# A change to a kernel

A Trainium2 kernel in raw Bass. Each change is traced through the code before it is run; then its result is given, and at the end why.

## The inputs

From the reference program:

~~~python
D_MODEL = 1024
BATCH = 1
SEQ = 256
DEPTH = 2
GRID_W = 64
CTX_LEN = 256
N_MIXERS = 2
EPS = 1e-6
N_MOD = 6
M_HEADS = 8
M_DK = 64
M_DV = 128
M_CHUNK = 64
M_CONV = 3
M_F_BIAS = 3.5
H_HEADS = 8
H_DK = 128
H_DV = 128
H_CHUNK = 32
FFN_HIDDEN = 2816
N_EXPERTS = 8
TOP_K = 2
EXPERT_HIDDEN = 2816
F32 = jnp.float32
kernel_name = 'hybrid_mlstm_hgrn2_moe_dit'
_drawn_inputs = setup_inputs
def setup_inputs(seed: int = 0) -> dict:
    key = jax.random.key(seed)
    keys = jax.random.split(key, 24)
    D = D_MODEL
    n_even = (DEPTH + 1) // 2
    n_odd = DEPTH // 2
    m_in = 2 * M_HEADS * M_DK + 2 * M_HEADS * M_DV + 4 * M_HEADS
    h_in = 3 * H_HEADS * H_DK + 2 * H_HEADS * H_DV
    def nrm(k, shape, scale):
        return jax.random.normal(k, shape, jnp.float32) * scale
    gate_offset = jnp.tile(jnp.array([0.0, M_F_BIAS, 0.0, M_F_BIAS], jnp.float32)[:, None], (1, M_HEADS))
    return {
        'x': nrm(keys[0], (BATCH, SEQ, D), 1.0),
        'c': nrm(keys[1], (BATCH, D), 1.0),
        'ctx': nrm(keys[2], (BATCH, CTX_LEN, D), 1.0),
        'c_ctx': nrm(keys[3], (D,), 1.0),
        'mod_w': nrm(keys[4], (DEPTH, D, N_MOD * D), 0.5 * D ** -0.5),
        'mod_b': nrm(keys[5], (DEPTH, N_MOD * D), 0.02),
        'norm_g': 1.0 + nrm(keys[6], (DEPTH, 4, D), 0.1),
        'm_w_in': nrm(keys[7], (n_even, D, m_in), D ** -0.5),
        'm_b_gate': gate_offset + nrm(keys[8], (n_even, 4, M_HEADS), 0.5),
        'm_w_conv': nrm(keys[9], (n_even, M_CONV, 2 * M_HEADS * M_DK), M_CONV ** -0.5),
        'm_g_head': 1.0 + nrm(keys[10], (n_even, M_HEADS * M_DV), 0.1),
        'm_w_out': nrm(keys[11], (n_even, M_HEADS * M_DV, D), (M_HEADS * M_DV) ** -0.5),
        'h_w_in': nrm(keys[12], (n_odd, D, h_in), D ** -0.5),
        'h_b_f': nrm(keys[13], (n_odd, 2, H_HEADS * H_DK), 0.1),
        'h_lb_raw': nrm(keys[14], (n_odd, 2, H_HEADS * H_DK), 1.0),
        'h_g_head': 1.0 + nrm(keys[15], (n_odd, H_HEADS * H_DV), 0.1),
        'h_w_out': nrm(keys[16], (n_odd, H_HEADS * H_DV, D), (H_HEADS * H_DV) ** -0.5),
        'f_w_gu': nrm(keys[17], (n_even, D, 2 * FFN_HIDDEN), D ** -0.5),
        'f_w_down': nrm(keys[18], (n_even, FFN_HIDDEN, D), FFN_HIDDEN ** -0.5),
        'e_w_router': nrm(keys[19], (n_odd, D, N_EXPERTS), D ** -0.5),
        'e_b_router': nrm(keys[20], (n_odd, N_EXPERTS), 0.01),
        'e_w_gu': nrm(keys[21], (n_odd, N_EXPERTS, D, 2 * EXPERT_HIDDEN), D ** -0.5),
        'e_w_down': nrm(keys[22], (n_odd, N_EXPERTS, EXPERT_HIDDEN, D), EXPERT_HIDDEN ** -0.5),
    }
def setup_inputs(seed=0):
    import zlib
    import numpy as np
    out = dict(_drawn_inputs(seed))
    spreads = {}
    factors = {'h_b_f': 2.876, 'e_b_router': 8.0}
    for name, (base, spread) in spreads.items():
        noise = np.random.default_rng([zlib.crc32(name.encode()), seed]).standard_normal(out[name].shape)
        drawn = base * np.exp(spread * noise) if base else spread * noise
        out[name] = jnp.asarray(drawn.astype(out[name].dtype))
    for name, factor in factors.items():
        out[name] = (out[name] * factor).astype(out[name].dtype)
    return out
~~~

## The kernel

This version passes the check below. Parts that the changes do not touch are left out, as marked.

~~~python
from contextlib import ExitStack
import concourse.bass as bass
from concourse import mybir
from concourse.alu_op_type import AluOpType as ALU
F32 = mybir.dt.float32
F32R = mybir.dt.float32r
I32 = mybir.dt.int32
U8 = mybir.dt.uint8
ACT = mybir.ActivationFunctionType
AX = mybir.AxisListType
P = 128
D = 1024
KD = D // P
CTX, LAT = 256, 256
T = CTX + LAT
NT = T // P
# ... lines 17 to 20 left out
DV = 128
# ... lines 22 to 29 left out
W_PIECE = KD * P
# ... lines 31 to 34 left out
RING = 2
SLOT = KD * HALF
# ... lines 37 to 62 left out
        self.count = [0] * RING
# ... lines 64 to 123 left out
class Background:
# ... lines 125 to 127 left out
    def __init__(self, k, sem):
        self.k, self.nc = k, k.nc
        self.loaded = [sem(f"bg_loaded{i}") for i in range(BG_RING)]
        self.used, self.summed, self.taken = sem("bg_used"), sem("bg_summed"), sem("bg_taken")
        self.bias_in, self.gain_in, self.cleared = sem("bg_bias_in"), sem("bg_gain_in"), sem("bg_cleared")
        self.first_op, self.first_step, self.gains_before = [0], [0], [0]
# ... lines 134 to 149 left out
    def load(self, sp, i):
        q, c = i // KD, i % KD
        layer, m = self.MODS[q]
        if c == 0:
            if q in self.CLEARED:
                sp.wait_ge(self.cleared, self.CLEARED[q])
            if q:
                sp.wait_ge(self.used, self.ops_through((q - 1) * KD))
            sp.dma_start(self.bias_rows[q][0:1, :], self.k.a["mod_b"][layer:layer + 1, m * D:(m + 1) * D]).then_inc(self.bias_in, 16)
        if i >= BG_RING:
            sp.wait_ge(self.used, self.ops_through(i - BG_RING))
        sp.dma_start(self.slot(i), self.k.a["mod_w"][layer, c * P:(c + 1) * P, m * D:(m + 1) * D]).then_inc(self.loaded[i % BG_RING], 16)
# ... lines 162 to 166 left out
    def op(self, dve, i, n):
# ... lines 168 to 172 left out
        if c == 0:
            if n == 0:
                dve.wait_ge(self.bias_in, 16 * (q + 1))
                if q in self.ACC_BEFORE:
                    dve.wait_ge(self.summed, self.first_step[self.ACC_BEFORE[q] + 1])
# ... lines 178 to 182 left out
    def item(self, dve, i):
        for n in range(len(self.streams(i // KD))):
            self.op(dve, i, n)
    def sum(self, pe, q, n, bank, taken):
        k, streams = self.k, self.streams(q)
        pe.wait_ge(self.used, self.first_op[q + 1])
        if taken:
            pe.wait_ge(self.taken, taken)
        if self.is_gate(q):
            j, half = streams[n // 2], n % 2
            last = self.nc.tensor.matmul(k.ps[:, bank, :], k.ones[:, :], self.acc[q][j][:, half * HALF:(half + 1) * HALF],
                                         start=True, stop=True)
        else:
            for j in streams:
                for c in range(KD):
                    last = self.nc.tensor.matmul(k.ps[:, bank, 2 * c + j:2 * c + j + 1], self.acc[q][j][:, c * P:(c + 1) * P],
                                                 k.ones[:, 0:1], start=True, stop=True)
        last.then_inc(self.summed, 1)
    def take(self, dve, q, n, bank):
        k, streams = self.k, self.streams(q)
        layer, m = self.MODS[q]
        dve.wait_ge(self.summed, self.first_step[q] + n + 1)
        if self.is_gate(q):
            dve.wait_ge(self.gain_in, 16 * self.gains_before[q + 1])
            j, half = streams[n // 2], n % 2
            gate = k.gate[:, m // 3, j, half * HALF:(half + 1) * HALF]
            self.nc.vector.tensor_tensor(gate, gate, k.ps[:, bank, :], ALU.mult).then_inc(self.taken, 1)
        else:
            j0, j1 = streams[0], streams[-1] + 1
            self.nc.vector.tensor_copy(k.mod_cols[:, m, :, j0:j1],
                                       k.ps[:, bank, 0:2 * KD].rearrange("p (c j) -> p c j", j=2)[:, :, j0:j1]).then_inc(self.taken, 1)
    def scale(self, dve, q):
        layer, m = self.MODS[q]
        dve.wait_ge(self.taken, self.first_step[q + 1])
        mod_scale(self.k, layer, m // 3)
class SideVector:
    def __init__(self, k, m):
# ... lines 220 to 222 left out
        self.added, self.summed, self.taken = k.sem("side_added"), k.sem("side_summed"), k.sem("side_taken")
# ... lines 224 to 232 left out
    def load(self, sp, c):
        if c >= 2:
            sp.wait_ge(self.scaled, 2 * (c - 1))
        sp.dma_start(self.slots[c % 2], self.k.a["mod_w"][0, c * P:(c + 1) * P, self.m * D:(self.m + 1) * D]).then_inc(self.loaded[c % 2], 16)
    def multiply(self, act, n):
# ... lines 238 to 242 left out
        self.nc.scalar.activation(self.product, self.slots[c % 2], ACT.Copy, scale=self.k.c_cols[:, c, j:j + 1]).then_inc(self.scaled, 1)
# ... lines 244 to 252 left out
    def sum(self, pe, bank):
        pe.wait_ge(self.added, 2 * KD)
        for j in range(2):
            for c in range(KD):
                last = self.nc.tensor.matmul(self.k.ps[:, bank, 2 * c + j:2 * c + j + 1], self.acc(j)[:, c * P:(c + 1) * P],
                                             self.k.ones[:, 0:1], start=True, stop=True)
        last.then_inc(self.summed, 1)
    def take(self, dve, bank):
        dve.wait_ge(self.summed, 1)
        self.nc.vector.tensor_copy(self.k.mod_cols[:, self.m, :, :],
                                   self.k.ps[:, bank, 0:2 * KD].rearrange("p (c j) -> p c j", j=2)).then_inc(self.taken, 1)
# ... lines 264 to 269 left out
def opening(k):
# ... lines 271 to 283 left out
    with nc.Block() as block:
        @block.sync
        def _(sp):
            def unit(n):
# ... lines 288 to 323 left out
        def _(act):
# ... lines 325 to 352 left out
            nc.scalar.activation(k.rms[:, 0:NT], k.ssq[:, 0:NT], ACT.Sqrt, bias=k.eps[:, 0:1], scale=1.0 / D).then_inc(root, 1)
# ... lines 354 to 363 left out
        def _(pe):
# ... lines 365 to 371 left out
            def turn_row(n):
                pe.wait_ge(row_copied, n + 1)
                for c in range(4):
                    at = (4 * n + c) * 2
# ... lines 376 to 448 left out
def norm_in(k, name, which, tiles, column_major=False, u_cols=None):
    u_cols = k.u_cols if u_cols is None else u_cols
# ... lines 451 to 453 left out
    t0, t1 = tiles[0], tiles[-1] + 1
# ... lines 455 to 462 left out
    with nc.Block() as block:
        @block.scalar
        def _(act):
# ... lines 466 to 468 left out
            act.wait_ge(squared, len(tiles))
            nc.scalar.activation(k.rms[:, t0:t1], k.ssq[:, t0:t1], ACT.Sqrt, bias=k.eps[:, 0:1],
                                 scale=1.0 / D).then_inc(root, 1)
            for c in range(1, KD, 2):
                act.wait_ge(turned, c + 1)
                for j in streams:
                    src, dst = views(c, j)
                    nc.scalar.activation(dst, src, ACT.Identity, bias=k.mod_cols[:, 3 * which, c, j:j + 1],
                                         scale=k.mod_scale[:, which, c, j:j + 1])
        @block.vector
        def _(dve):
            dve.wait_ge(root, 1)
            nc.vector.reciprocal(k.rstd[:, t0:t1], k.rms[:, t0:t1]).then_inc(recip, 1)
# ... lines 482 to 499 left out
def residual_scalar(k, act, r, tiles, copies, summed=None):
    nc = k.nc
    if copies:
        for n, i in enumerate(tiles):
            act.wait_ge(r.ready, r.ready_value(i, 0))
            nc.scalar.activation(k.tok[:, i, 0:HALF], k.ps[:, r.bank(i, 0), :], ACT.Copy).then_inc(r.copied_a, 1)
    for n, i in enumerate(tiles):
# ... lines 507 to 513 left out
        nc.scalar.activation(k.rms[:, i:i + 1], k.ssq[:, i:i + 1], ACT.Sqrt, bias=k.eps[:, 0:1],
                             scale=1.0 / D).then_inc(r.root, 1)
def residual_vector(k, dve, r, tiles, which, copies):
    nc = k.nc
    if copies:
        for n, i in enumerate(tiles):
            dve.wait_ge(r.ready, r.ready_value(i, 1))
            nc.vector.tensor_copy(k.tok[:, i, HALF:D], k.ps[:, r.bank(i, 1), :]).then_inc(r.copied_b, 1)
# ... lines 522 to 528 left out
def residual_sems(k, name, bank, ready_value):
    r = Names()
    r.bank, r.ready_value = bank, ready_value
# ... lines 532 to 534 left out
class TileTail:
    def __init__(self, k, name, gate, norm, banks, u, column_major, t0=0):
        self.k, self.nc, self.gate, self.norm, self.banks, self.u, self.column_major = k, k.nc, gate, norm, banks, u, column_major
# ... lines 538 to 540 left out
        self.links, self.t0 = 0, t0
# ... lines 542 to 545 left out
    def root_of_y(self, act, i, rest=None):
        k = self.k
        self.nc.scalar.activation(k.rms[:, i:i + 1], k.ssq[:, i:i + 1], ACT.Sqrt, bias=k.eps[:, 0:1] if rest is None else rest,
                                  scale=1.0 / D).then_inc(self.root, 1)
    def squares_of_resid(self, act, i):
        k = self.k
        act.wait_ge(self.added, i - self.t0 + 1)
        self.nc.scalar.activation(k.tok[:, i, :], k.resid[:, i, :], ACT.Square, accum_out=k.ssq2[:, i:i + 1]).then_inc(self.squared2, 1)
        act.wait_ge(self.squared2, i - self.t0 + 1)
        self.nc.scalar.activation(k.rms2[:, i:i + 1], k.ssq2[:, i:i + 1], ACT.Sqrt, bias=k.eps[:, 0:1], scale=1.0 / D).then_inc(self.root2, 1)
    def normalize(self, act, i):
        k = self.k
        act.wait_ge(self.recip2, i - self.t0 + 1)
        self.nc.scalar.activation(k.tok[:, i, :], k.resid[:, i, :], ACT.Copy, scale=k.rstd2[:, i:i + 1]).then_inc(self.normed, 1)
    def into_resid(self, dve, i, parts):
        k, nc = self.k, self.nc
        dve.wait_ge(self.root, i - self.t0 + 1)
# ... lines 563 to 572 left out
    def reciprocal(self, dve, i):
        k = self.k
        dve.wait_ge(self.root2, i - self.t0 + 1)
        self.nc.vector.reciprocal(k.rstd2[:, i:i + 1], k.rms2[:, i:i + 1]).then_inc(self.recip2, 1)
    def turn(self, pe, i):
        k = self.k
        pe.wait_ge(self.normed, i - self.t0 + 1)
# ... lines 580 to 589 left out
    def shifted_by_scalar(self, act, j):
        k = self.k
        act.wait_ge(self.turned, 2 * j + 2 - self.t0)
        for c in range(KD // 2, KD):
            src, dst = self.column(c, j)
            self.nc.scalar.activation(dst, src, ACT.Identity, bias=k.mod_cols[:, 3 * self.norm, c, j:j + 1],
                                      scale=k.mod_scale[:, self.norm, c, j:j + 1])
    def shifted_by_vector(self, dve, j):
        k = self.k
        dve.wait_ge(self.turned, 2 * j + 2 - self.t0)
# ... lines 600 to 603 left out
class Pieces:
    def __init__(self, k, name, u0, kinds, jobs, ready, high, low, u_raw=None, late=None):
        self.nc, self.s, self.u0, self.kinds, self.jobs, self.ready = k.nc, k.stream, u0, kinds, jobs, ready
        self.high, self.low, self.u_raw, self.late = high, low, u_raw, late or {}
# ... lines 608 to 610 left out
        self.count = 4 * len(kinds)
# ... lines 612 to 620 left out
    def parts(self, p):
        high, low = self.late[p] if p in self.late else (self.high[p % 2], self.low[p % 2])
        return self.view(high, p), self.view(low, p)
    def done(self, p):
        if self.by_rows(p) and p % 4 < 3:
            return self.rows_used, sum(self.by_rows(i) and i % 4 < 3 for i in range(p + 1))
        return self.ready, (self.jobs[p // 4][-1] if self.by_rows(p) else self.jobs[p // 4][p % 4]) + 1
    def split_high(self, act, p):
        if p >= self.count:
# ... lines 630 to 632 left out
        if p >= 2 and p not in self.late:
            act.wait_ge(*self.done(p - 2))
        self.nc.scalar.activation(self.parts(p)[0], self.raw(p), ACT.Copy).then_inc(self.high_done, 1)
    def split_low(self, dve, p):
        if p >= self.count:
# ... lines 638 to 641 left out
    def split_u_high(self, act):
        for c in range(KD):
            self.nc.scalar.activation(self.k.u_high[:, c, :], self.u_raw[:, c, :], ACT.Copy).then_inc(self.u_high_done, 1)
            if c in (1, 3):
                self.split_high(act, c // 2)
    def split_u_low(self, dve):
        for c in range(KD):
            dve.wait_ge(self.u_high_done, c + 1)
            self.nc.vector.tensor_tensor(self.k.u_low[:, c, :], self.u_raw[:, c, :], self.k.u_high[:, c, :].bitcast(F32),
# ... lines 651 to 653 left out
def mlstm_in(k):
# ... lines 655 to 659 left out
    units = 7
    jobs = [list(range(4 * u, 4 * u + 4)) for u in range(6)]
    w = Pieces(k, "m", u0 + 1, ["columns"] * 2 + ["rows"] * 2 + ["columns"] * 2, jobs, job_ready, k.m_parts_high, k.m_parts_low, k.u_raw)
# ... lines 663 to 670 stand in the diff
        def _(sp):
            bg.load_gain(sp, 0)
            for i in range(2):
                bg.load(sp, i)
            side.load(sp, 1)
            s.send(sp, u0 + 3)
            side.load_bias(sp)
            side.load(sp, 0)
            s.send(sp, u0 + 4)
            for c in (2, 3):
                side.load(sp, c)
            for r in range(5, 24):
                if r % 4 == 1:
                    s.send(sp, u0 + 4 + r // 4)
                if r in loads_at:
                    bg.load(sp, loads_at[r])
                if r in (6, 8, 10, 12):
                    side.load(sp, r // 2 + 1)
        @block.tensor
        def _(pe):
            s.arrived(pe, u0)
            w_gate = rows_of(4 * HEADS)(s.slot(u0))
            for c in range(KD):
                last = nc.tensor.matmul(k.ps[0:32, 0, :], w_gate[:, c, :], k.u_raw[:, c, :], start=(c == 0), stop=(c == KD - 1))
            last.then_inc(gates_ready, 1)
            def bank_free(r):
                if r >= 12:
                    pe.wait_ge(job_copied, r - 3)
                elif r >= 4:
# ... lines 700 to 730 left out
            for r in range(24):
                (rows_piece if w.by_rows(r) else columns_piece)(r)
                if r == 0:
                    pe.wait_ge(gates_copied, 2)
                    for g in range(2):
                        nc.tensor.matmul(k.ps[0:16, 6 + g, :], k.gate_sel[0:32, 2 * g, :], k.gates_f[0:32, :],
                                         start=True, stop=False)
# ... lines 738 to 747 stand in the diff
                    pe.wait_ge(scan_ready, 1)
                    for q, src in enumerate((k.scan_a, k.scan_a_rev, k.scan_e, k.scan_e_rev)):
                        for i in range(NT):
# ... lines 751 to 754 left out
        def _(act):
            def gates():
# ... lines 757 to 759 left out
                nc.scalar.activation(k.scan_t[0:16, :], k.scan_t[0:16, :], ACT.Exp, scale=-1.0).then_inc(act_own, 1)
                act.wait_ge(act_own, 2)
                nc.scalar.activation(k.scan_t[0:16, :], k.scan_t[0:16, :], ACT.Ln, bias=1.0).then_inc(scan_input, 1)
            def copy(r):
# ... lines 764 to 766 left out
                elif r < 16:
# ... lines 768 to 771 left out
                else:
# ... lines 773 to 775 left out
                    elif r == 20:
                        act.wait_ge(side.summed, 1)
                    nc.scalar.activation(k.o_cols[:, r - 16, :], k.ps[:, 1 + r % 4, :], ACT.Sigmoid).then_inc(job_copied, 1)
            w.split_u_high(act)
            for r in range(24):
# ... lines 781 to 783 left out
                elif r % 4 < 3:
# ... lines 785 to 793 left out
                if r == 15:
                    act.wait_ge(exp_ready, 1)
                    nc.scalar.activation(k.scan_e[0:16, :], k.scan_e[0:16, :], ACT.Exp, scale=-1.0).then_inc(act_own, 1)
# ... lines 797 to 802 left out
        def _(dve):
# ... lines 804 to 822 left out
            for r in range(8):
# ... lines 824 to 837 left out
                if r == 3:
                    scan()
                if r in items_at:
# ... lines 841 to 849 stand in the diff
            for dst, src in ((k.scan_a_rev, k.scan_a), (k.scan_m_rev, k.scan_m), (k.scan_e_rev, k.scan_e)):
                last = nc.vector.tensor_copy(dst[0:16, :].rearrange("p (s t) -> p s t", s=2),
                                             src[0:16, :].rearrange("p (s t) -> p s t", s=2)[:, :, ::-1])
# ... lines 853 to 861 stand in the diff
                nc.vector.tensor_copy(k.a_cols[:, :, 8 * d:8 * d + 8], c[:, 0, d, :, 8 * d:8 * d + 8])
                nc.vector.tensor_copy(k.e_cols[:, :, 8 * d:8 * d + 8], c[:, 1, d, :, 8 * d:8 * d + 8])
SEEN = {0: [(0, 4), (1, 4), (2, 4), (3, 4)], 1: [(0, 4), (0, 4), (2, 3), (2, 4)]}
# ... lines 865 to 871 left out
def mlstm_heads(k):
# ... lines 873 to 882 left out
    with nc.Block() as block:
        @block.tensor
        def _(pe):
            def scores(h):
# ... lines 887 to 889 left out
                for j in range(NT):
                    bank, col = score_cols(j)
                    t0 = 0 if j < 2 else 256
                    last = nc.tensor.matmul(k.ps[:, bank, col + t0:col + T], k.qk[base:base + 64, 4 + h // 2, j * P:(j + 1) * P],
                                            k.qk[base:base + 64, h // 2, t0:T], start=True, stop=True)
# ... lines 895 to 904 left out
            def values(n):
# ... lines 906 to 909 left out
                for i in range(NT):
                    js = SOURCES[d][i]
                    for m, j in enumerate(js):
# ... lines 913 to 919 left out
            for n in range(turns):
                if n % 2 == 0 and n:
                    scores(n // 2)
                    spread_m(n)
# ... lines 924 to 931 stand in the diff
            def squares_of(h):
                act.wait_ge(added, h + 1)
                if h >= 2:
                    act.wait_ge(squares, NT * (h - 1))
                for i in range(NT):
                    at = ((h % 2) * NT + i) * DV
                    nc.scalar.activation(k.junk[:, at:at + DV], k.tok[:, i, h * DV:(h + 1) * DV], ACT.Square,
                                         accum_out=k.head_sum[:, i * HEADS + h:i * HEADS + h + 1]).then_inc(squares, 1)
            nc.scalar.activation(k.m_pick[0:16, :], k.ident[0:16, 0:16], ACT.Copy).then_inc(m_split, 1)
            for d, src in enumerate((k.scan_m, k.scan_m_rev)):
                act.wait_ge(m_split, 2 * d + 1)
                nc.scalar.activation(k.m_high[0:16, d, :], src[0:16, :], ACT.Copy).then_inc(m_split, 1)
            for n in range(turns):
# ... lines 945 to 948 left out
                for j in range(NT):
                    t0, t1 = (x * P for x in SEEN[d][j])
                    if n:
                        act.wait_ge(probs, 4 * (n - 1) + j + 1)
                    nc.scalar.activation(decay[:, j, t0:t1], k.ps[:, 3 + d, t0:t1], ACT.Exp, scale=-1.0,
# ... lines 954 to 957 left out
            nc.scalar.activation(sums, sums, ACT.Sqrt, bias=k.eps[:, 0:1], scale=1.0 / DV).then_inc(rooted, 1)
        @block.vector
        def _(dve):
            chain = Chain(dve, own)
            for d, src in enumerate((k.scan_m, k.scan_m_rev)):
                dve.wait_ge(m_split, 2 * d + 2)
                nc.vector.tensor_tensor(k.m_low[0:16, d, :], src[0:16, :], k.m_high[0:16, d, :].bitcast(F32), ALU.subtract).then_inc(m_split, 1)
            def weigh(n):
# ... lines 966 to 969 left out
                for j in range(NT):
                    t0, t1 = (x * P for x in SEEN[d][j])
                    bank, col = score_cols(j)
                    dve.wait_ge(weighed, 4 * n + j + 1)
                    nc.vector.scalar_tensor_tensor(out=prob[:, n % 2, j, t0:t1], in0=k.ps[:, bank, col + t0:col + t1],
                                                   scalar=SHIFT, in1=decay[:, j, t0:t1], op0=ALU.mult,
# ... lines 976 to 987 left out
                nc.vector.tensor_tensor(part[:, d, :].rearrange("p (i c) -> p i c", i=NT), out[:, :, 0:DV],
                                        den.unsqueeze(2).to_broadcast([P, NT, DV]), ALU.mult).then_inc(summed, 1)
            for n in range(turns):
# ... lines 991 to 1000 stand in the diff
            chain.link(nc.vector.reciprocal(sums, sums))
            for i in range(NT):
                scale_heads(k, nc.vector, i, i, 0, HEADS - 1)
        @block.gpsimd
        def _(pool):
# ... lines 1006 to 1010 left out
            for n in range(turns):
                d = n % 2
                pool.wait_ge(probs, 4 * n + 4)
                flat = k.u_area[:, d * NT * T:(d + 1) * NT * T]
                diag = bass.AP(flat.tensor, flat.offset, [list(flat.ap[0]), [T + P, NT], [1, P]])
                sign = 1 if d == 0 else -1
                pool.affine_select(out=diag, in_=diag, compare_op=ALU.is_ge, fill=0.0, base=0,
                                   pattern=[[0, NT], [sign, P]], channel_multiplier=-sign).then_inc(masked, 1)
# ... lines 1019 to 1025 stand in the diff
    squared, rooted, normed = k.sem(name + "_hsq"), k.sem(name + "_hroot"), k.sem(name + "_hnormed")
# ... lines 1027 to 1033 stand in the diff
    sums_of = lambda n: k.head_sum[:, n * HEADS:(n + 1) * HEADS]
    split_behind = (0, 2, 5, 7)
    h_cols = k.big[:, 0:KD * T].rearrange("p (c t) -> p c t", c=KD)
# ... lines 1037 to 1043 stand in the diff
                load_expert_unit(k, sp, 0, 0)
                sp.wait_ge(w.low_done, 8)
                load_expert_unit(k, sp, 0, 1)
                load_expert_unit(k, sp, 0, 2)
        @block.scalar
        def _(act):
            if heads_scaled:
                h = HEADS - 1
                for i in tiles:
# ... lines 1053 to 1056 left out
                nc.scalar.activation(sums, sums, ACT.Sqrt, bias=k.eps[:, 0:1], scale=1.0 / DV).then_inc(rooted, 1)
            else:
                for n, i in enumerate(tiles):
                    nc.scalar.activation(k.sq[:, n, :], k.tok[:, i, :], ACT.Square).then_inc(squared, 1)
                for n in range(n_t):
                    act.wait_ge(own, n + 1)
                    nc.scalar.activation(sums_of(n), sums_of(n), ACT.Sqrt, bias=k.eps[:, 0:1], scale=1.0 / DV).then_inc(rooted, 1)
            for h in range(HEADS):
                act.wait_ge(cols_copied, h + 1)
                nc.scalar.activation(k.u_high[:, h, col0:col0 + width], h_cols[:, h, col0:col0 + width], ACT.Copy).then_inc(w.u_high_done, 1)
                if h in split_behind:
                    w.split_high(act, split_behind.index(h))
            for p in range(len(split_behind), w.count):
                w.split_high(act, p)
            for n, i in enumerate(tiles):
# ... lines 1072 to 1076 left out
            rest = k.ssq_b[:, t0:t0 + n_t]
            nc.scalar.activation(rest, rest, ACT.Identity, bias=k.eps[:, 0:1], scale=1.0 / D).then_inc(rest_ready, 1)
            act.wait_ge(rest_ready, 1)
            def squares_of_y(i):
                n = i - t0
# ... lines 1082 to 1087 left out
            squares_of_y(t0)
            for i in tiles[1:]:
# ... lines 1090 to 1094 left out
            tail.squares_of_resid(act, tiles[-1])
            tail.normalize(act, tiles[-1])
            tail.shifted_by_scalar(act, 1)
        @block.vector
        def _(dve):
# ... lines 1100 to 1111 left out
            if not heads_scaled:
# ... lines 1113 to 1116 left out
                for n, i in enumerate(tiles):
# ... lines 1118 to 1121 left out
            for h in range(HEADS):
                dve.wait_ge(turned, h + 1)
                src, gate, dst = k.ps[:, 4 + h % 4, 0:width], gate_of(h), h_cols[:, h, col0:col0 + width]
                if column_major:
# ... lines 1126 to 1128 left out
                nc.vector.scalar_tensor_tensor(out=dst, in0=src, scalar=k.vcol[:, gain0 + h:gain0 + h + 1], in1=gate,
                                               op0=ALU.mult, op1=ALU.mult).then_inc(cols_copied, 1)
                if h:
                    low(h - 1)
                if h in split_behind:
                    w.split_low(dve, split_behind.index(h))
# ... lines 1135 to 1143 stand in the diff
                tail.into_resid(dve, i, y_of(i))
            if n_t == NT:
                tail.shifted_by_vector(dve, 0)
            tail.reciprocal(dve, tiles[-1])
            tail.shifted_by_vector(dve, 1)
        @block.tensor
        def _(pe):
            def turn(h):
                if h >= 4:
                    pe.wait_ge(cols_copied, h - 3)
                if heads_scaled and h == HEADS - 1:
                    pe.wait_ge(normed, n_t)
                for n, i in enumerate(tiles):
# ... lines 1157 to 1159 left out
            if not heads_scaled:
# ... lines 1161 to 1175 left out
            for p in range(4):
                pe.wait_ge(w.low_done, p + 1)
                for i in tiles:
# ... lines 1179 to 1181 left out
                if p < 3:
                    last.then_inc(w.rows_used, 1)
                if p < 2:
# ... lines 1185 to 1194 stand in the diff
    nc, s, u0 = k.nc, k.stream, k.plan["f_up"]
    chunks = [min(F_GROUP, FC - f) for f in range(0, FC, F_GROUP)]
    units = [c // 2 + -(-c // 4) for c in chunks]
# ... lines 1198 to 1218 left out
    def late(g, c, p):
        return g == last_g and p >= 2 * c + LATE
    def piece(area, g, c, p):
        if late(g, c, p):
            return (k.fd_high if area is k.fw_high else k.fd_low)[:, p - 2 * c - LATE, :]
        b = area[:, (p % W_BUFS) * W_PIECE:(p % W_BUFS + 1) * W_PIECE]
# ... lines 1225 to 1227 left out
    for g, c in enumerate(chunks):
# ... lines 1229 to 1232 left out
    sent_at = {at - 2: n for n, at in last_of.items()}
    bg = k.bg
# ... lines 1235 to 1237 left out
    loads_at = {2 * y - 3: (16 + y,) for y in range(2, two_ops + 2)}
    loads_at.update({at: tuple(i + 2 for i in items if i + 2 < 56) for at, items in ones_at.items()})
    SUMS = {(1, 2): (2, ((0, 6), (1, 7)), 0), (1, 4): (2, ((2, 6), (3, 7)), bg.first_step[2] + 2),
            (1, 10): (3, ((0, 6),), bg.first_step[3]), (2, 2): (4, ((0, 6),), 0), (2, 10): (5, ((0, 6), (1, 7)), bg.first_step[5])}
    with nc.Block() as block:
        @block.sync
        def _(sp):
            bg.load_gain(sp, 2)
            for i in (16, 17):
                bg.load(sp, i)
            for at in range(sum(3 * c for c in chunks)):
                if at in sent_at:
                    s.send(sp, u0 + sent_at[at] + RING + 1)
                for i in loads_at.get(at, ()):
                    bg.load(sp, i)
                if at == 2 * two_ops:
                    sp.wait_ge(bg.taken, bg.first_step[3])
                    bg.load_gain(sp, 5)
        @block.tensor
        def _(pe):
            pe.nop().then_inc(used, W_BUFS)
            def group(g, c):
                for p in range(2 * c):
                    q, side = p // 2, p % 2
                    bank = 2 * (q % 3) + side
                    if q < 3:
                        pe.wait_ge(y_added, g * 8 + (bank + 1))
# ... lines 1265 to 1275 left out
                    if (g, p) in SUMS:
                        m, steps_banks, taken = SUMS[g, p]
# ... lines 1278 to 1280 left out
                for f in range(LATE if g == last_g else c):
# ... lines 1282 to 1285 left out
                    for i in range(NT):
                        if f == 0 and i < 3:
                            pe.wait_ge(mult_done, g * F_GROUP + (2 + max(q for q in range(c) if q % 3 == i) + 1))
                        elif f == 0 and g:
                            pe.wait_ge(bg.taken, bg.first_step[4 if g == 1 else 6])
# ... lines 1291 to 1331 left out
        def _(act):
            def split(g, c, p):
# ... lines 1334 to 1336 left out
                act.wait_ge(used, W_BUFS + g * per + 2 * c if late(g, c, p) else g * per + (p + 1))
# ... lines 1338 to 1348 left out
            for m in range(KD):
                nc.scalar.activation(k.u_high[:, m, :], k.u_raw[:, m, :], ACT.Copy).then_inc(u_high, 1)
# ... lines 1351 to 1375 left out
        def _(dve):
# ... lines 1377 to 1400 left out
            def post_and_mod(g, c, p):
                post(g, c, p)
                at = g * per + p
# ... lines 1404 to 1413 left out
            for m in range(KD):
                dve.wait_ge(u_high, m + 1)
                nc.vector.tensor_tensor(k.u_low[:, m, :], k.u_raw[:, m, :], k.u_high[:, m, :].bitcast(F32), ALU.subtract).then_inc(u_low, 1)
# ... lines 1417 to 1435 left out
def hgrn_in(k):
# ... lines 1437 to 1453 left out
    bg = k.bg
    items_at = {p: 54 + p if p < 10 else 52 + p for p in (*range(2, 10), *range(12, 20))}
# ... lines 1456 to 1461 left out
    with nc.Block() as block:
# ... lines 1463 to 1515 left out
        def _(act):
            def take(n):
                u, kind, i = jobs[n]
                if not by_act[n]:
                    return
                act.wait_ge(ready, n + 1)
                if kind == "f_row":
                    dst = k.f_rows[:, i, u * HALF:(u + 1) * HALF]
                    nc.scalar.activation(dst, k.ps[:, n % BANKS, :], ACT.Sigmoid).then_inc(copied_a, 1)
                elif kind == "f_col":
                    c = (u % 2) * 4 + i
                    col = (u // 2) * KD + c
                    nc.scalar.activation(k.f_cols[:, u // 2, c, :], k.ps[:, n % BANKS, 0:LAT], ACT.Sigmoid,
                                         bias=k.vcol[:, 104 + col:105 + col]).then_inc(copied_a, 1)
                else:
                    c = (u - 8) * 4 + i
                    nc.scalar.activation(k.g_cols(c), k.ps[:, n % BANKS, 0:LAT], ACT.Sigmoid).then_inc(copied_a, 1)
# ... lines 1533 to 1548 left out
        def _(dve):
            chain = Chain(dve, own)
            def take(n):
                u, kind, i = jobs[n]
                if kind == "f_row":
                    dve.wait_ge(*freed(n))
                    f = k.f_rows[:, i, u * HALF:(u + 1) * HALF]
                    kk = k.k_rows[:, i, u * HALF:(u + 1) * HALF]
                    chain.link(nc.vector.scalar_tensor_tensor(out=kk, in0=f, scalar=-1.0, in1=lb[:, u * HALF:(u + 1) * HALF],
                                                              op0=ALU.add, op1=ALU.mult))
                    chain.link(nc.vector.tensor_tensor(f, f, kk, ALU.subtract))
                    chain.link(nc.vector.tensor_scalar(kk, f, -1.0, 1.0, ALU.mult, ALU.add))
                    nc.vector.tensor_scalar(f, f, 2.0 ** -63, None, ALU.max).then_inc(f_made, 2)
                elif kind == "f_col":
                    dve.wait_ge(*freed(n))
                    c = (u % 2) * 4 + i
                    col = (u // 2) * KD + c
                    f = k.f_cols[:, u // 2, c, :]
                    nc.vector.tensor_scalar(f, f, k.lb_rest[:, col:col + 1], k.lb_col[:, col:col + 1], ALU.mult, ALU.add)
                elif kind == "v":
                    dve.wait_ge(ready, n + 1)
                    nc.vector.tensor_copy(k.v_rows[:, i, (u - 4) * HALF:(u - 3) * HALF], k.ps[:, n % BANKS, :]).then_inc(copied_v, 1)
                elif kind == "q":
                    dve.wait_ge(ready, n + 1)
                    nc.vector.tensor_copy(k.q_cols[:, (u - 6) * 4 + i, :], k.ps[:, n % BANKS, 0:LAT]).then_inc(copied_v, 1)
# ... lines 1574 to 1645 left out
def hgrn_pairs(k):
    nc = k.nc
    q_made, k_made, q_grown, k_grown, ends_made = (k.sem("hp_" + n) for n in ("q_made", "k_made", "q_grown", "k_grown", "ends_made"))
    paired, taken, sum_made, joined = (k.sem("hp_" + n) for n in ("paired", "taken", "sum_made", "joined"))
# ... lines 1650 to 1660 left out
    with nc.Block() as block:
        @block.tensor
        def _(pe):
            for level in range(-1, LEVELS + 1):
                for g in range(2):
# ... lines 1666 to 1673 left out
                    if n >= 4:
                        pe.wait_ge(taken, 2 * (n - 3))
                    for i in range(2):
                        bank = (n % 4) * 2 + i
# ... lines 1678 to 1690 left out
        def _(dve):
# ... lines 1692 to 1695 left out
            def take(level, g):
                n = (level + 1) * 2 + g
                for i in range(2):
                    bank = (n % 4) * 2 + i
                    dve.wait_ge(paired, 2 * n + i + 1)
                    src = k.ps[:, bank, :].rearrange("p (h t) -> p h t", h=G)
                    near, cross = k.pair_near[:, g, i, :, :], k.pair_cross[:, g, i, :, :]
                    if level < 0:
                        nc.vector.tensor_tensor(near, src, k.ident[:, :].unsqueeze(1).to_broadcast([P, G, P]),
                                                ALU.mult).then_inc(taken, 1)
                    elif level < LEVELS:
                        dve.wait_ge(taken, 2 * (n - 2) + i + 1)
                        nc.vector.copy_predicated(near, k.level_mask[:, level, :].unsqueeze(1).to_broadcast([P, G, P]),
                                                  src).then_inc(taken, 1)
                    else:
                        nc.vector.tensor_copy(cross, src).then_inc(taken, 1)
# ... lines 1712 to 1884 left out
def experts(k):
# ... lines 1886 to 1927 left out
    with nc.Block() as block:
# ... lines 1929 to 2038 left out
        def _(act):
# ... lines 2040 to 2058 left out
            def y_high(pieces, half):
                act.wait_ge(S.used, pieces + E_BUFS)
                nc.scalar.activation(k.ey_high[:, half * HALF:(half + 1) * HALF], k.ps[:, 4 + half, :], ACT.Copy,
                                     scale=k.list_weight[:, 0:1]).then_inc(S.y_high, 1)
            for p in range(E_BUFS):
                split(0, p)
            with act.Fori(0, n) as ps_:
# ... lines 2066 to 2068 left out
                nc.scalar.activation(k.list_weight[:, 0:1], k.slot_no[:, 0:1], ACT.Copy, scale=0.0).then_inc(S.pcleared, 1)
# ... lines 2070 to 2097 left out
        def _(dve):
# ... lines 2099 to 2112 left out
            def take(m):
                dve.wait_ge(S.list_turned, m + 1)
                for c in range(KD):
                    last = nc.vector.tensor_scalar(k.list_raw[:, c, :], k.ps[:, 4 + c // 4, (c % 4) * P:(c % 4 + 1) * P],
                                                   k.mod_scale[:, 1, c, 1:2], k.mod_cols[:, 3, c, 1:2], ALU.mult, ALU.add)
                last.then_inc(S.list_made, 1)
# ... lines 2119 to 2129 left out
            def y_low(count, half):
                dve.wait_ge(S.y_high, count)
# ... lines 2132 to 2134 left out
            def add(count, half):
                for i in range(2):
                    dve.wait_ge(S.scattered, count + i + 2)
# ... lines 2138 to 2200 left out
def hybrid_mlstm_hgrn2_moe(nc, a, out, stages=99):
    with ExitStack() as stack:
# ... lines 2203 to 2217 left out
        k.ones, k.ident, k.before, k.after = (sb(n, [P, P]) for n in ("ones", "ident", "before", "after"))
# ... lines 2219 to 2240 left out
        def at(name, words, first, dtype=F32):
            return nc.alloc_sbuf_tensor_at(name, [P, words], dtype, offset=base + 4 * first)[:, :]
        chunked = lambda area: area.rearrange("p (c t) -> p c t", c=KD)
        k.u_area = at("u_area", KD * T, 0)
        k.u_cols = k.u_area.rearrange("p (c t) -> p c t", c=KD)
        k.u_high, k.u_low = chunked(at("u_high", KD * T, 0, F32R)), chunked(at("u_low", KD * T, KD * T, F32R))
        k.ring = at("ring", RING * SLOT, 2 * KD * T)
        bg_at = 2 * KD * T + RING * SLOT
# ... lines 2249 to 2251 left out
        big_at = bg_at + 4 * D
        k.big = at("big", big_words, big_at)
        k.u_raw = chunked(k.big[:, KD * T:2 * KD * T])
# ... lines 2255 to 2262 left out
        k.o_cols = k.big[:, KD * T:2 * KD * T].rearrange("p (c t) -> p c t", c=KD)
        k.vaug = k.big[:, 2 * KD * T:big_words].rearrange("p (i h c) -> p i h c", i=NT, h=HEADS)
        k.sq = k.big[:, 2 * KD * T:2 * KD * T + NT * D].rearrange("p (i n) -> p i n", i=NT)
        k.late_rows = at("late_rows", 4 * D, big_at + 2 * KD * T, F32R)
# ... lines 2267 to 2271 left out
        k.g_cols = lambda c: k.gate[:, c // 4, 0, (c % 4) * LAT:(c % 4 + 1) * LAT]
# ... lines 2273 to 2280 left out
        k.m_pick = at("m_pick", 16, KD * T + 4 * T, F32R)
# ... lines 2282 to 2298 left out
        k.first_units = [k.u_area, at("first_unit1", KD * T, KD * T), bg_area, k.big[:, 0:KD * T]]
        k.bg = Background(k, lambda name: stack.enter_context(nc.semaphore(name)))
        near, far = ({j: bg_area[:, (2 + j) * D:(3 + j) * D] for j in range(2)}, {j: k.ex[:, (2 + j) * D:(3 + j) * D] for j in range(2)})
        k.bg.acc = {q: far if q in (3, 5) else {1: near[0]} if q >= 6 else near for q in range(9)}
        k.bias_zero = k.gate[:, 1, 0, :]
        k.bg.bias_rows = {q: k.bias_zero if q < 2 else k.junk if q < 7 else near[1] for q in range(9)}
        words = 4 * NT * D
        resid_first, tok_first, ex_first, junk_first = ((resid_at - base + n * words) // 4 for n in (0, 1, 3, 4))
        spare = big_at + big_words
        m_parts = [at(f"m_part{n}", W_PIECE, first, F32R) for n, first in
                   enumerate((tok_first + HALF, tok_first + HALF + D, tok_first + HALF + 2 * D, spare))]
        h_parts = [at(f"h_part{n}", W_PIECE, first, F32R) for n, first in
                   enumerate((resid_first, resid_first + D, junk_first, spare))]
        k.out_parts = [at(f"out_part{n}", W_PIECE, (resid_at - base + 3 * words) // 4 + n * W_PIECE, F32R) for n in range(4)]
        k.m_parts_high, k.m_parts_low, k.h_high, k.h_low = m_parts[:2], m_parts[2:], h_parts[:2], h_parts[2:]
        area = {}
        def place_tokens():
            first_word = (resid_at - base) // 4
            k.tok_high = at("tok_high", 2 * D, first_word + 2 * NT * D, F32R).rearrange("p (i n) -> p i n", i=2)
            k.tok_low = at("tok_low", 2 * D, first_word + NT * D + 2 * D, F32R).rearrange("p (i n) -> p i n", i=2)
        def place_ring():
            assert E_RING * E_SLOT == RING * SLOT + 4 * D
            k.e_ring = at("e_ring", E_RING * E_SLOT, 2 * KD * T)
            k.e_loaded = [sem(f"e_loaded{i}") for i in range(E_RING)]
        def place_experts():
            for first, end, group in ((0, 2 * KD * T, (("w_high3", E_PIECE, F32R), ("e_hid", 2 * HALF, F32), ("hid_h", FC * P, F32R),
                                                       ("list_h", KD * P, F32R), ("list_l", KD * P, F32R))),
                                      (big_at, spare + D, (*((f"w_high{b}", E_PIECE, F32R) for b in range(3)),
# ... lines 2327 to 2331 left out
                for name, words, dtype in group:
                    area[name] = at(name, words, first, dtype)
# ... lines 2334 to 2339 left out
            k.list_h, k.list_l, k.hid_h, k.hid_l = (area[n].rearrange("p (c t) -> p c t", t=P) for n in ("list_h", "list_l", "hid_h", "hid_l"))
        CLEAR_AT = 4
        order = [
# ... lines 2343 to 2357 stand in the diff
        ]
        for n, stage in enumerate(order[:stages]):
            stage()
            if n == CLEAR_AT:
                nc.clear_and_free_semaphores(list(stage_sems))
# ... lines 2363 to 2382 left out
~~~

## The check

Each version is built for the chip and then run in the instruction-level simulator with its race detector on. The run must end, and the outputs must be finite and agree with the reference within bounds. A version can fail by a data race, a semaphore race, a deadlock, NaN or inf, wrong values, a read of memory that it has not written, or a refusal by the build. The simulator fills memory that was never written with NaN and refuses most reads of bytes that still belong to an earlier tile.

## Change 1, to the kernel above

~~~diff
--- before.py
+++ after.py
@@ -663,8 +663,8 @@
     s.release[u0] = (gates_ready, 1)
     pre = k.junk
     bg = k.bg
-    items_at = {r: r - 5 if r < 13 else r - 8 for r in (*range(5, 13), *range(16, 24))}
-    loads_at = {r: r - 3 if r < 13 else r - 6 for r in (*range(5, 13), *range(16, 22))}
+    items_at = {r: r - 9 for r in range(9, 17)}
+    loads_at = {r: r - 7 for r in range(9, 15)}
     side = SideVector(k, 3)
     with nc.Block() as block:
         @block.sync
@@ -738,10 +738,10 @@
                         last = nc.tensor.matmul(k.ps[0:16, 6 + g, :], k.gate_sel[0:32, 2 * g + 1, :], k.gates_b[0:32, :],
                                                 start=False, stop=True)
                     last.then_inc(picked, 1)
-                if r == 14:
+                if r == 18:
                     for n, bank in enumerate((5, 6, 7, 0)):
                         bg.sum(pe, 0, n, bank, 0)
-                if r == 18:
+                if r == 19:
                     pe.wait_ge(bg.taken, bg.first_step[1])
                     side.sum(pe, 5)
                 if r == 20:
@@ -841,9 +841,6 @@
                     bg.item(dve, items_at[r])
             for r in range(8, 18):
                 w.split_low(dve, r + 2)
-                if r == 15:
-                    for n, bank in enumerate((5, 6, 7, 0)):
-                        bg.take(dve, 0, n, bank)
                 if r in items_at:
                     bg.item(dve, items_at[r])
             dve.wait_ge(act_own, 3)
@@ -853,9 +850,11 @@
             last.then_inc(scan_ready, 1)
             for r in range(18, 24):
                 w.split_low(dve, r + 2)
+                if r == 18:
+                    for n, bank in enumerate((5, 6, 7, 0)):
+                        bg.take(dve, 0, n, bank)
                 if r == 20:
                     side.take(dve, 5)
-                bg.item(dve, items_at[r])
             dve.wait_ge(cols_ready, 1)
             c = k.ps[:, 0, 0:256].rearrange("p (q r i h) -> p q r i h", q=2, r=2, h=16)
             for d in range(2):
@@ -924,8 +923,6 @@
                     spread_m(n + 1)
                 if n:
                     values(n - 1)
-                if n == 3:
-                    k.bg.sum(pe, 1, 0, 7, 0)
             values(turns - 1)
         @block.scalar
         def _(act):
@@ -991,10 +988,6 @@
                 weigh(n)
                 if n:
                     finish(n - 1)
-                if n == 5:
-                    k.bg.take(dve, 1, 0, 7)
-                elif n == 6:
-                    k.bg.scale(dve, 1)
             finish(turns - 1)
             dve.wait_ge(rooted, 1)
             sums = head_sums(k, 0, HEADS - 1)
@@ -1019,7 +1012,7 @@
                 if d == 1 and n > 1:
                     add(n // 2 - 1)
             add(HEADS - 1)
-def mixer_out(k, name, unit, tiles, gain0, gate_of, column_major, heads_scaled, late_high, late_low, u_next):
+def mixer_out(k, name, unit, tiles, gain0, gate_of, column_major, heads_scaled, u_next, vector=None):
     nc, s, u0 = k.nc, k.stream, k.plan[unit]
     n_t = len(tiles)
     t0 = tiles[0]
@@ -1027,7 +1020,8 @@
     turned, cols_copied, own = k.sem(name + "_hturned"), k.sem(name + "_hcols"), k.sem(name + "_hown")
     first_half, first_squared, rest_ready = k.sem(name + "_first_half"), k.sem(name + "_first_squared"), k.sem(name + "_rest_ready")
     tail = TileTail(k, name + "_tail", 0, 1, k.ps.rearrange("p (b j t) n -> p j b t n", b=2, j=2), u_next, False, t0)
-    late = {4 + q: (late_high[:, q * W_PIECE:(q + 1) * W_PIECE], late_low[:, q * W_PIECE:(q + 1) * W_PIECE]) for q in range(4)}
+    late = {6 + q: tuple(k.late_rows[:, n * W_PIECE:(n + 1) * W_PIECE] for n in (2 * q, 2 * q + 1)) for q in range(2)}
+    bg = k.bg
     w = Pieces(k, name, u0, ["rows"] * 2, [range(n_t), range(n_t, 2 * n_t)], first_half, k.out_parts[:2], k.out_parts[2:], late=late)
     width = n_t * P
     col0 = t0 * P
@@ -1037,7 +1031,13 @@
     with nc.Block() as block:
         @block.sync
         def _(sp):
+            if vector:
+                for i in range(vector * KD, vector * KD + 2):
+                    bg.load(sp, i)
             s.send(sp, u0 + 2 + RING)
+            if vector:
+                for i in range(vector * KD + 2, (vector + 1) * KD):
+                    bg.load(sp, i)
             if column_major:
                 load_expert_unit(k, sp, 0, 3)
                 sp.wait_ge(w.low_done, 4)
@@ -1135,9 +1135,15 @@
                 if heads_scaled and h == 1:
                     last_head()
             low(HEADS - 1)
-            for p in range(len(split_behind), w.count):
+            items = list(range(vector * KD, (vector + 1) * KD)) if vector else []
+            for n, p in enumerate(range(len(split_behind), w.count)):
+                for i in items[2 * n:2 * n + 2]:
+                    bg.item(dve, i)
                 w.split_low(dve, p)
             y_of = lambda i: [k.ps[:, i, :], k.ps[:, 4 + i, :]]
+            if vector:
+                bg.take(dve, vector, 0, 7)
+                bg.scale(dve, vector)
             tail.into_resid(dve, t0, y_of(t0))
             for i in tiles[1:]:
                 tail.reciprocal(dve, i - 1)
@@ -1185,10 +1191,14 @@
                     turn(2 * p + 4)
                     turn(2 * p + 5)
             for i in tiles:
+                if vector and i == tiles[-1]:
+                    pe.wait_ge(bg.taken, bg.first_step[vector + 1])
                 for p in range(4, 8):
                     pe.wait_ge(w.low_done, p + 1)
                     last = products(p, i)
                 last.then_inc(tail.ready, 1)
+                if vector and i == t0:
+                    bg.sum(pe, vector, 0, 7, 0)
             for i in tiles:
                 tail.turn(pe, i)
 def feed_forward(k):
@@ -2343,15 +2353,13 @@
             lambda: opening(k),
             lambda: mlstm_in(k),
             lambda: mlstm_heads(k),
-            lambda: mixer_out(k, "mo", "m_out", range(NT), 88, lambda h: k.o_cols[:, h, :], False, True,
-                              k.late_rows, at("late_m", 4 * D, bg_at, F32R), k.u_raw),
+            lambda: mixer_out(k, "mo", "m_out", range(NT), 88, lambda h: k.o_cols[:, h, :], False, True, k.u_raw, 1),
             lambda: feed_forward(k),
             lambda: hgrn_in(k),
             lambda: hgrn_state(k),
             lambda: hgrn_pairs(k),
             lambda: hgrn_values(k),
-            lambda: (place_ring(), mixer_out(k, "ho", "h_out", (2, 3), 96, k.g_cols, True, False, k.late_rows,
-                                            at("late_h", 4 * D, big_at + KD * T, F32R), k.u_cols)),
+            lambda: (place_ring(), mixer_out(k, "ho", "h_out", (2, 3), 96, k.g_cols, True, False, k.u_cols)),
             lambda: (place_tokens(), routing(k)),
             lambda: (place_experts(), experts(k)),
             lambda: finish(k),
~~~

### Trace

1. The hunks, in order.
   - `mlstm_in` tables: items 0..7 now run at r=9..16, and loads 2..7 at r=9..14. Items 8..15 leave the stage. Touches the `bg` slots, `loaded`, `used`.
   - PE: `bg.sum(pe, 0, ...)` on banks 5,6,7,0 moves to r=18, and the `taken` wait with `side.sum` on bank 5 moves to r=19.
   - DVE: the takes leave r=15. They return at r=18, and `bg.item` leaves the last loop.
   - `mlstm_heads`: sum, take and scale of q=1 (bank 7) are removed.
   - `mixer_out` signature: `late` shrinks to pieces 6 and 7 in `late_rows`, and `vector` is added.
   - `mixer_out` SP: loads 8,9, then `s.send`, then loads 10..15.
   - `mixer_out` DVE: items 8..15 in pairs ahead of split_low(4..7), then take and scale.
   - `mixer_out` PE: sum into bank 7 after tile t0, and a `taken` wait before the last tile.
   - `order`: the calls lose the late areas, and "mo" passes 1.

2. Tables. r=9 gives item 0 and r=16 gives item 7. Load 2 stands at r=9 and item 2 at r=11. Load 7 stands at r=14 and item 7 at r=16. Every item 0..7 has a load: 0 and 1 come from `for i in range(2)`. At r=9 SP first does `s.send(sp, u0 + 6)`. DVE performs `w.split_low(dve, 11)` before item 0 at r=9, so a release at 12 low pieces does not need load 2. At r=13 split_low(15) stands before item 5's load is needed again: items up to 3 are done at r=12, with loads through 5 already issued. No cycle.

3. Bank sums in `mlstm_in`. Does PE at r=19 wait for something behind it? `pe.wait_ge(bg.taken, bg.first_step[1])` wants 4. DVE takes at r=18, after split_low(20), whose high part waits for `done(18)`, the job of piece 18. PE has issued that piece before the wait. The sum needs `used` through item 7 (DVE r=16), also earlier. Bank 5 is rewritten by `side.sum` only after the four takes. Bank 0, used later by the scan columns, is freed by the same wait. DVE's `side.take` at r=20 and ACT's `side.summed` wait at r=20 follow the sum at r=19. Closed by the `taken` wait.

4. `mlstm_heads` removals. A later consumer of the q=1 step counts is feed_forward, which uses `bg.first_step[2] + 2`. The q=1 single step is still counted, now in `mixer_out`, so cumulative `summed` and `taken` values agree: 4 after q=0, 5 after q=1.

5. Late pieces. Pieces 4 and 5 now reuse `self.high[p % 2]`. `split_high` has `act.wait_ge(*self.done(p - 2))`. For p=4, done(2) is `rows_used` 3, which `if p < 3: last.then_inc(w.rows_used, 1)` supplies. For p=5, done(3) is `first_half` at jobs[0][-1]+1 = 4; its increment is in a left-out line. Pieces 6 and 7 take `late_rows` chunks 0..3, 4*W_PIECE = 4096 words = 4*D. No overrun.

6. What does `s.send(sp, x)` do? Its body is left out, so its meaning is derived from callers. `RING = 2`, so two units are resident. In `mlstm_in` there are 7 units, u0..u0+6, and `s.send(sp, u0 + 4 + r // 4)` at r=21 gives u0+9. Read inclusively, that is the first unit of feed_forward, and with two slots it would overwrite the first unit of `mixer_out` before that stage runs. So the argument must be an exclusive end: u0+9 sends unit u0+8, replacing u0+6. This fits r=5: u0+5 sends u0+4 over u0+2, whose last piece, 7, is split as `split_low(dve, r + 2)` at r=5. It fits feed_forward too: `sent_at = {at - 2: n ...}` with end `u0 + n + RING + 1` sends n+2 over n.

7. Units at entry of "mo". The last send of `mlstm_in` leaves mo units u0 and u0+1 resident. These are exactly the units of `["rows"] * 2` (eight pieces) and they fill both slots. No stage before mo can put unit u0+2 or u0+3 there.

8. The send in mo. `s.send(sp, u0 + 2 + RING)` has end u0+4, so it sends u0+2 and u0+3, the first two units of feed_forward. Feed_forward's first own send, n=0, has end +3 and assumes both present. Unit u0+2 goes over u0, which is free after pieces 0..3. Unit u0+3 goes over u0+1, which is free only after pieces 4..7 have been read. The release entry is in left-out lines, but any value that protects the slot must include `split_low(dve, 7)`, which reads piece 7 from it. The expert branch shows the same thresholds: `sp.wait_ge(w.low_done, 4)`, then `sp.wait_ge(w.low_done, 8)`.

9. The DVE side in mo: items = 8..15.
   - n=0: item 8, item 9, split_low(4).
   - n=1: item 10, item 11, split_low(5).
   - n=3: item 14, item 15, split_low(7).

   Loads 8 and 9 precede the send, so n=0 goes through and `low_done` reaches 5. Item 10 needs its load to have arrived. The load of 10 stands in `for i in range(vector * KD + 2, (vector + 1) * KD): bg.load(sp, i)`, after the send. Does SP get there? SP sends u0+2 once `low_done` is 4, then waits for the release of u0+1, which needs piece 7's low split, i.e. `low_done` 8. DVE stands at item 10 with `low_done` 5. SP waits on DVE and DVE waits on SP: a cycle.

10. Can the cycle be avoided? Loads 0..7 were used up in `mlstm_in`, and nothing in `mlstm_heads` loads item 10 in the printed lines. Could item 10 skip its arrival wait? The wait is in left-out lines of `op`, but `loaded` exists only for this, and a missing wait would read a slot before its DMA. Could the send wait less? Only if it overwrote pieces still being read. Before the change nothing in mo followed the send except `column_major` work, so blocking there was harmless. The send used to gate no DVE work; now it does.

11. The remaining places, briefly. PE's sum into bank 7 follows the first tile (banks 0 and 4), while `h=7`'s read of bank 7 precedes split_low(4) on DVE. Tile 3's second half in bank 7 is held by `pe.wait_ge(bg.taken, bg.first_step[vector + 1])`, value 5. `bg.scale` runs before `tail.reciprocal`, whose semaphore leads through `normed` and `turned` to ACT's reads of `mod_scale`. The Trainium skill's page "TensorE: Matmul & The Clock Gate" gives VectorE and ScalarE strict FIFO queues. The accumulators of q=1 lie in `bg_area`, where the old `late_m` no longer lives. The gate area holding `bias_zero` is next filled by a gain in feed_forward. No earlier fault.

12. Weighing. Stages before mo complete. In mo the SP and DVE streams block each other on every schedule, at item 10 against the release of unit u0+1. No data fault was found to precede it. The remaining doubt is the hidden body of `send`, though ring arithmetic in two other stages fixes its meaning. The forecast is a deadlock.

Verdict before the run: it deadlocks (chance of passing: 8 in 100).

### Result

The version deadlocked.

~~~text
DeadlockException: Deadlock detected!
simulate(): machine quiescent with 11 timeline(s) still parked — deadlock:
  Core 0: DVE waits for SP, SP waits for DVE.
  The program has branches, so an instruction said to be still to come may never run.
  Core 0: DVE is stuck at I-2561 (EventSemaphore, just before kernel.py:180): bg_loaded0 (Sem103) is 80 and must be >= 96. SP I-2386 (DMACopy, kernel.py:161) would add 16, but comes 2 instructions after I-2383, where SP is stuck; 30 more instructions would add to it.
  Core 0: SP is stuck at I-2383 (DMACopy, kernel.py:78): mo_low_done (Sem198) is 5 and must be >= 8. DVE I-2571 (TensorTensor, kernel.py:641) would add 1, but comes 6 instructions after I-2561, where DVE is stuck; 2 more instructions would add to it.
  Core 0: PE is stuck at I-2827 (EventSemaphore, just before kernel.py:1178): mo_low_done (Sem198) is 5 and must be >= 6. DVE I-2571 (TensorTensor, kernel.py:641) would add 1, but comes 6 instructions after I-2561, where DVE is stuck; 2 more instructions would add to it.
  Core 0: PL is stuck at I-3028 (EventSemaphore, just before kernel.py:1383): barrier_Pool_Activa
~~~

## Trying a fix

Steps 8 to 10 found this. `bg_loaded0` at 80 means the load of item 10 is missing. `mo_low_done` at 5 holds `s.send` short of 8, and DVE waits before `split_low(5)`. All eight loads have to stand before the send, since no item needs the sent units.

~~~diff
--- before.py
+++ after.py
@@ -1033,10 +1033,7 @@
         def _(sp):
             if vector:
-                for i in range(vector * KD, vector * KD + 2):
+                for i in range(vector * KD, (vector + 1) * KD):
                     bg.load(sp, i)
             s.send(sp, u0 + 2 + RING)
-            if vector:
-                for i in range(vector * KD + 2, (vector + 1) * KD):
-                    bg.load(sp, i)
             if column_major:
                 load_expert_unit(k, sp, 0, 3)
~~~

Loads 10 to 15 now wait only for `used`, which earlier items supply, so DVE can reach `split_low(7)` and bring `low_done` to 8 for the send. Both units of the stage are already resident. The order without `vector` stays the same. The remaining risk lies in code that never ran: the sum and take in bank 7, the shared pieces 4 and 5, and the later call with the smaller `late` areas. Chance of passing: 85 in 100.

The patched version passed the check.

The run confirms that the cycle is gone and that no second fault stood behind it in the simulator; the patched version was not run on a chip. It cures the fault and keeps the change. The patch gives up an overlap: the refill with unit u0+2, free to start at `low_done` 4 by the release that step 8 infers, now stands behind load 15. The send as one call does have to stand behind all eight loads, because its last unit waits for `split_low(7)`, which DVE reaches only after item 15. That no item needs the sent units makes the move safe, not necessary. By the same inferred reading of `send`, whose body is left out, a separate `s.send(sp, u0 + 1 + RING)` could stay ahead of loads 10 to 15. The try counts pieces 4 and 5 among code that never ran, but piece 4 had run: `mo_low_done` was 5, and PE was already waiting for 6.

## Why change 1 failed

A wait holds back every later instruction of its queue, as the message and the code show. Before the change no DVE work stood behind the ring refill, so its wait for all eight low splits was harmless. A chip would hang too (not run); the Trainium skill's page "Debugging Trainium Hangs" lists unsatisfiable semaphore waits as a cause.

The trace in hindsight. The forecast was right. Step 9 decided it, with steps 6 to 8 supplying the threshold. Steps 6, 8 and 10 inferred the left-out bodies of `send` and `op`; the result bears out what the verdict took from them, the release of the second slot after all eight low splits and the arrival wait of item 10. The run of the failing version also shows that the stages before "mo" do not deadlock. Step 3's order on PE and step 11's remark on where the gain is next filled rest partly on left-out lines. Step 11 found no second fault, and the patched version passed.

To carry over. When loads are added to a queue behind a ring refill, check whether the refill's release depends on work that the consumer does only after using those loads; list both engines' orders with the semaphore values.
